# A change to a kernel

A Trainium2 kernel in Tile. Each change is traced through the code before it is run; then its result is given, and at the end why.

## The inputs

From the reference program:

~~~python
D_MODEL = 1024
BATCH = 1
SEQ = 2048
DEPTH = 1
MLSTM_HEADS = 4
MLSTM_WIDTH = 768
MLSTM_HD = MLSTM_WIDTH // MLSTM_HEADS
MLSTM_CONV = 4
GLA_HEADS = 4
GLA_WIDTH = 768
GLA_KEY_WIDTH = GLA_WIDTH // 2
GLA_DK = GLA_KEY_WIDTH // GLA_HEADS
GLA_DV = GLA_WIDTH // GLA_HEADS
GLA_GATE_RANK = 16
GLA_GATE_TAU = 16.0
S5_WIDTH = 512
S5_GROUP = 16
S5_GROUPS = S5_WIDTH // S5_GROUP
S5_STATE = 64
DT_MIN = 1e-3
DT_MAX = 1e-1
CHUNK = 64
EPS = 1e-6
IN_SIZES = (MLSTM_WIDTH, MLSTM_WIDTH, MLSTM_WIDTH, MLSTM_WIDTH, MLSTM_HEADS, MLSTM_HEADS, MLSTM_WIDTH,
            GLA_KEY_WIDTH, GLA_KEY_WIDTH, GLA_WIDTH, GLA_GATE_RANK, GLA_WIDTH,
            S5_WIDTH, S5_WIDTH,
            3 * D_MODEL)
IN_WIDTH = sum(IN_SIZES)
kernel_name = 'hybrid_mlstm_gla_s5_gated_block'
~~~

The reference program's inputs, by name, type and shape:

~~~text
x: float32 [1, 2048, 1024]
norm_w: float32 [1, 1024]
w_in: float32 [1, 1024, 10264]
mlstm_conv: float32 [1, 4, 1536]
mlstm_gate_b: float32 [1, 2, 4]
mlstm_norm: float32 [1, 768]
gla_w_alpha: float32 [1, 16, 384]
gla_b_alpha: float32 [1, 384]
gla_norm: float32 [1, 768]
s5_lam_re: float32 [1, 32, 64]
s5_lam_im: float32 [1, 32, 64]
s5_log_dt: float32 [1, 32]
s5_B_re: float32 [1, 32, 64, 16]
s5_B_im: float32 [1, 32, 64, 16]
s5_C_re: float32 [1, 32, 16, 64]
s5_C_im: float32 [1, 32, 16, 64]
s5_D: float32 [1, 512]
s5_w_glu: float32 [1, 512, 512]
w_branch_mlstm: float32 [1, 768, 1024]
w_branch_gla: float32 [1, 768, 1024]
w_branch_s5: float32 [1, 512, 1024]
w_out: float32 [1, 1024, 1024]
final_norm: float32 [1024]
~~~

## The kernel

This version passes the check below. Parts that the changes do not touch are left out, as marked.

~~~python
import math
from contextlib import ExitStack
import concourse.bass as bass
import concourse.tile as tile
from concourse import mybir
from concourse._compat import with_exitstack
F32 = mybir.dt.float32
F32R = mybir.dt.float32r
U32 = mybir.dt.uint32
AF = mybir.ActivationFunctionType
ALU = mybir.AluOpType
PSUM = bass.MemoryType.PSUM
DRAM = bass.MemoryType.DRAM
S = 2048
DM = 1024
TB = 512
NB = S // TB
CH = 128
NC = TB // CH
KD = DM // 128
EPS = 1e-6
LEVELS = (64, 32, 16, 8, 4, 2, 1)
CU, CZ = 0, 512
BV = (1024, 1432)
BQ, BK = 1816, 2200
BZ = (2584, 2968)
MA = (3352, 5272)
HP = (((0, 0, 96, 0), (1, 96, 32, 0)),
      ((1, 0, 32, 32), (1, 32, 32, 64), (2, 64, 64, 0)),
      ((2, 0, 32, 64), (3, 32, 32, 0), (3, 64, 32, 32), (3, 96, 32, 64)))
GT = 7192
SC = 0.25 * 192 ** -0.5
T8 = 8
NJ = S // T8
JB = TB // T8
GB = 4
GM = 2
B4 = 5
WB = 3
HS = 2
HB = 64
CF = 0
ORD = (1, 0, 2)
HOIST = (1, 1, 1, 1)
GH = (0, 0, 0, 0)
RB = 4
T2 = 5
YL = 6
T2B = 16
GBF = 6
VB = 6
LAG = (0, 1, 2)
MAGIC = 12582912.0
@with_exitstack
def hybrid_kernel(ctx: ExitStack, tc: tile.TileContext, a):
    nc = tc.nc
    x, w_in, out = a["x"], a["w_in"], a["out"]
    const = ctx.enter_context(tc.tile_pool(name="const", bufs=1))
    dram = ctx.enter_context(tc.tile_pool(name="dram", bufs=1, space=DRAM))
    hn_p = ctx.enter_context(tc.tile_pool(name="hn", bufs=2))
    w_p = ctx.enter_context(tc.tile_pool(name="w", bufs=2))
    psd = ctx.enter_context(tc.tile_pool(name="psd", bufs=4, space=PSUM))
    psm = ctx.enter_context(tc.tile_pool(name="psm", bufs=4, space=PSUM))
    def ld(name, shape, src=None, dt=F32):
        t = const.tile(shape, dt, name=name)
        nc.sync.dma_start(out=t, in_=a[name] if src is None else src)
        return t
    ident = ld("ident", [128, 128])
    mhalf = const.tile([128, 8], F32, name="mhalf")
    nc.gpsimd.memset(mhalf, -0.5)
    hnd = dram.tile([NB, 128, KD, 2, TB], F32, name="hnd")
    y_a = dram.tile([NB, 128, 16, TB], F32, name="y_a")
    u_d = dram.tile([T8, 32, 16, NJ], F32, name="u_d")
    y_d = dram.tile([T8, 32, 16, NJ], F32, name="y_d")
    m_d = dram.tile([NB, 4, TB], F32, name="m_d")
    z_d = dram.tile([NB, 4, 128, TB], F32, name="z_d")
    def split(hi, lo, src):
        nc.scalar.copy(out=hi, in_=src)
        nc.vector.tensor_tensor(out=lo, in0=src, in1=hi.bitcast(F32), op=ALU.subtract)
    pool_lo = [False]
    def wload(src, k, n, keep=None):
        if keep is not None and k in keep:
            return keep[k]
        raw = w_p.tile([128, 512], F32, tag="raw", name="raw", bufs=RB)
        nc.sync.dma_start(out=raw[:, 0:n], in_=src(k))
        if keep is not None:
            t = keep["pool"].tile([128, 2, 512], F32R, tag="keep", name="keep", bufs=KD)
            keep[k] = t[:, 0, :], t[:, 1, :]
            nc.scalar.copy(out=t[:, 0, :], in_=raw)
            nc.gpsimd.tensor_tensor(out=t[:, 1, :], in0=raw, in1=t[:, 0, :].bitcast(F32), op=ALU.subtract)
            return keep[k]
        hi = w_p.tile([128, 512], F32R, tag="whi", name="whi", bufs=WB)
        lo = w_p.tile([128, 512], F32R, tag="wlo", name="wlo", bufs=WB)
        if pool_lo[0] and k % 2:
            nc.scalar.copy(out=hi[:, 0:n], in_=raw[:, 0:n])
            nc.gpsimd.tensor_tensor(out=lo[:, 0:n], in0=raw[:, 0:n], in1=hi[:, 0:n].bitcast(F32), op=ALU.subtract)
        else:
            split(hi[:, 0:n], lo[:, 0:n], raw[:, 0:n])
        return hi, lo
    def dense_fm(src, nk, n, tiles, rhs, evict, keep=None):
        ps = []
        for m in range(len(tiles)):
            p = psd.tile([128, 512], F32, tag="d", name="d")
            ps.append(p)
        for k in range(nk):
            hi, lo = wload(src, k, n, keep)
            rh, rl = rhs(k)
            for m, (o, mm) in enumerate(tiles):
                nc.tensor.matmul(ps[m][0:mm, :], lhsT=hi[:, o:o + mm], rhs=rh, start=(k == 0), stop=False)
                nc.tensor.matmul(ps[m][0:mm, :], lhsT=hi[:, o:o + mm], rhs=rl, start=False, stop=False)
                nc.tensor.matmul(ps[m][0:mm, :], lhsT=lo[:, o:o + mm], rhs=rh, start=False, stop=(k == nk - 1))
        for m in range(len(tiles)):
            evict(m, ps[m])
    def dense_tm(src, nk, n, lhs, evict):
        ps = []
        for c in range(NC):
            p = psd.tile([128, 512], F32, tag="d", name="d")
            ps.append(p)
        for k in range(nk):
            hi, lo = wload(src, k, n)
            lh, ll = lhs(k)
            for c in range(NC):
                cs = slice(c * CH, (c + 1) * CH)
                nc.tensor.matmul(ps[c][:, 0:n], lhsT=lh[:, cs], rhs=hi[:, 0:n], start=(k == 0), stop=False)
                nc.tensor.matmul(ps[c][:, 0:n], lhsT=lh[:, cs], rhs=lo[:, 0:n], start=False, stop=False)
                nc.tensor.matmul(ps[c][:, 0:n], lhsT=ll[:, cs], rhs=hi[:, 0:n], start=False, stop=(k == nk - 1))
        for c in range(NC):
            evict(c, ps[c])
    def win(off, n):
        return lambda k: w_in[k * 128:(k + 1) * 128, off:off + n]
    def full(n):
        return [(i * 128, 128) for i in range(n // 128)]
    def rsqrt(dst, src, n, pool, scale):
        v = pool.tile([128, 8], F32, tag="rsq", name="rsq", bufs=4)
        nc.vector.tensor_scalar(out=v[:, 0:n], in0=src, scalar1=scale, scalar2=EPS, op0=ALU.mult, op1=ALU.add)
        nc.gpsimd.tensor_tensor(out=dst, in0=v[:, 0:n], in1=mhalf[:, 0:n], op=ALU.pow)
    mat_d = dram.tile([32 // GB, 128, GB, 3, 128], F32, name="mat_d")
    cs_d = dram.tile([32 // GB, 128, GB, 2, NJ], F32, name="cs_d")
    rho = const.tile([128, 32], F32, name="rho")
    s5_cm = tc.tile_pool(name="s5", bufs=1, side="right")
    s5 = s5_cm.__enter__()
    hn = {}
    def hn_rhs(k):
        return hn[k // 4][:, k % 4, 0, :], hn[k // 4][:, k % 4, 1, :]
    with tc.tile_pool(name="pre", bufs=2) as pre:
        nwb = pre.tile([128, DM], F32, name="nwb", bufs=1)
        hns = {}
        keep = {"pool": pre}
        def norm(b):
            hb = []
            for g in range(2):
                t = (pre if b % 2 else hn_p).tile([128, 4, 2, TB], F32R, tag="hn", name="hn", bufs=2)
                hb.append(t)
            hns[b] = hb
            for c in range(NC):
                r0 = b * TB + c * CH
                xt = pre.tile([128, DM], F32, tag="xt", name="xt", bufs=3)
                nc.sync.dma_start(out=xt, in_=x[r0:r0 + CH, :])
                if b == NB - 1 and c == 0:
                    nc.sync.dma_start(out=nwb, in_=a["norm_w"].partition_broadcast(128))
                xn = pre.tile([128, DM], F32, tag="xn", name="xn")
                ss = pre.tile([128, 1], F32, tag="ss", name="ss")
                nc.scalar.activation(out=xn, in_=xt, func=AF.Square, accum_out=ss)
                rs = pre.tile([128, 1], F32, tag="rs", name="rs")
                rsqrt(rs, ss, 1, pre, 1.0 / DM)
                nc.vector.scalar_tensor_tensor(out=xn, in0=xt, scalar=rs, in1=nwb, op0=ALU.mult, op1=ALU.mult)
                for g in range(2):
                    pt = psm.tile([128, 4, 128], F32, tag="m", name="pt")
                    for i in range(4):
                        k = g * 4 + i
                        nc.tensor.transpose(pt[:, i, :], xn[:, k * 128:(k + 1) * 128], ident)
                    split(hb[g][:, :, 0, c * CH:(c + 1) * CH], hb[g][:, :, 1, c * CH:(c + 1) * CH], pt)
        def spill(b):
            for g in range(2):
                nc.sync.dma_start(out=hnd[b, :, 4 * g:4 * g + 4], in_=hns[b][g].bitcast(F32))
        def proj_c(b, part):
            hb = hns[b]
            def rhs(k):
                return hb[k // 4][:, k % 4, 0, :], hb[k // 4][:, k % 4, 1, :]
            def ev_u(m, ps):
                us = pre.tile([128, T8, JB], F32, tag="us", name="us")
                nc.scalar.copy(out=us, in_=ps.rearrange("p (j s) -> p s j", s=T8))
                nc.sync.dma_start(
                    out=u_d[:, 8 * m:8 * m + 8, :, b * JB:(b + 1) * JB].rearrange("s g h j -> (g h) s j"), in_=us)
            def ev_z(m, ps):
                th = pre.tile([128, TB], F32, tag="th", name="th")
                nc.scalar.activation(out=th, in_=ps, func=AF.Tanh, scale=0.5)
                zt = pre.tile([128, TB], F32, tag="zt", name="zt")
                nc.vector.scalar_tensor_tensor(out=zt, in0=th, scalar=1.0, in1=ps, op0=ALU.add, op1=ALU.mult)
                nc.sync.dma_start(out=z_d[b, m], in_=zt)
            if part == 0:
                dense_fm(win(CU, 512), KD, 512, full(512), rhs, ev_u, keep)
            else:
                dense_fm(win(CZ, 512), KD, 512, full(512), rhs, ev_z)
        norm(NB - 1)
        proj_c(NB - 1, 0)
        sgn = ld("sgn", [128, 1])
        s5t = s5_setup(nc, a, s5, rho, sgn)
        for b in range(NB - 1, -1, -1):
            if b < NB - 1:
                proj_c(b, 0)
            if b:
# ... lines 203 to 206 left out
            for q in ((3 - b) * 2, (3 - b) * 2 + 1):
                s5_mats(nc, a, s5, s5t, psm, ident, mat_d, cs_d, q)
        hn.update(enumerate(hns[0]))
    s5_cm.__exit__(None, None, None)
    tl = ctx.enter_context(tc.tile_pool(name="tl", bufs=2, side="right"))
    mx = ctx.enter_context(tc.tile_pool(name="mx", bufs=2))
    gmask = const.tile([128, 7, 64], mybir.dt.uint8, name="gmask")
    gm32 = mx.tile([128, 7, 64], F32, tag="gE", name="gm32", bufs=2)
# ... lines 215 to 217 left out
    ones = const.tile([128, 1], F32, name="ones")
# ... lines 219 to 224 left out
    gb = const.tile([128, 2], F32, name="gb")
    for r in (32, 64):
        nc.sync.dma_start(out=gb[r:r + 4, :], in_=a["gate_b"])
    walpha = const.tile([128, 4, 96], F32, name="walpha")
    nc.gpsimd.memset(walpha, 0.0)
    nc.sync.dma_start(out=walpha[0:16], in_=a["w_alpha"])
    balpha = const.tile([128, 4], F32, name="balpha")
    nc.sync.dma_start(out=balpha[0:96, :], in_=a["b_alpha"])
    dskip = ld("s5_D", [128, 4])
    cst = const.tile([128, 2, 3, 193], F32, name="cst")
    nc.gpsimd.memset(cst, 0.0)
    gst = const.tile([128, 4, 192], F32, name="gst")
    nc.gpsimd.memset(gst, 0.0)
    hist = const.tile([128, 12, 3], F32, name="hist")
    nc.gpsimd.memset(hist, 0.0)
    gat = const.tile([128, TB], F32, name="gat")
    mcar = const.tile([128, 1], F32, name="mcar")
    nc.gpsimd.memset(mcar, 0.0)
    def logsig(dst, src, bias):
        t = mx.tile([128, TB + 3], F32, tag="t2k", name="ls", bufs=T2)
        v = t[0:dst.shape[0], 0:TB]
        nc.scalar.activation(out=v, in_=src, func=AF.Abs, bias=bias)
        nc.scalar.activation(out=v, in_=v, func=AF.Exp, scale=-1.0)
        nc.scalar.activation(out=v, in_=v, func=AF.Ln, bias=1.0)
        nc.vector.tensor_scalar(out=dst, in0=src, scalar1=bias, scalar2=0.0, op0=ALU.add, op1=ALU.min)
        nc.vector.tensor_tensor(out=dst, in0=dst, in1=v, op=ALU.subtract)
    def cumsum(dst, src):
        n = src.shape[0]
        for c in range(NC):
            cs = slice(c * CH, (c + 1) * CH)
            nc.vector.tensor_tensor_scan(out=dst[:, cs], data0=ones[0:n, 0:1].to_broadcast([n, CH]), data1=src[:, cs],
                                         initial=0.0, op0=ALU.mult, op1=ALU.add)
    def silu2(dst, src):
        t = mx.tile([128, TB + 3], F32, tag="t2k", name="th", bufs=T2)
        v = t[:, 0:src.shape[-1]]
        nc.scalar.activation(out=v, in_=src, func=AF.Tanh, scale=0.5)
        nc.vector.scalar_tensor_tensor(out=dst, in0=v, scalar=1.0, in1=src, op0=ALU.add, op1=ALU.mult)
    def emit_y(b, k0, c, y, nw, nw0):
        pt = psm.tile([128, 3, 128], F32, tag="m", name="pty")
        for i in range(3):
            nc.tensor.transpose(pt[:, i, :], y[:, i * 128:(i + 1) * 128], ident)
        ys = mx.tile([128, 3, CH], F32, tag="ys", name="ys")
        for i in range(3):
            nc.scalar.activation(out=ys[:, i, :], in_=pt[:, i, :], func=AF.Copy, scale=nw[:, nw0 + i:nw0 + i + 1])
        nc.sync.dma_start(out=y_a[b, :, k0 + nw0:k0 + nw0 + 3, c * CH:(c + 1) * CH], in_=ys)
    def gla_in(b):
        vts = {}
        tk = mx.tile([128, TB + 3], F32, tag="t2k", name="tkg", bufs=T2)
        tkg = tk[:, 0:TB].rearrange("p (c t) -> p c t", c=NC)
        nc.gpsimd.memset(tkg, 0.0)
        def ev_v(p):
            vt = vts[p] = []
            def ev(c, ps):
                t = mx.tile([128, 2, 193], F32, tag="v", name="v", bufs=VB)
                nc.scalar.copy(out=t[:, :, 0:192], in_=ps[:, 0:384].rearrange("p (h d) -> p h d", h=2))
                vt.append(t)
                if p == 0:
                    nc.vector.tensor_copy(out=tkg[:, c, 0:16], in_=ps[:, 384:400])
                    nc.vector.tensor_copy(out=tkg[:, c, 32:96].rearrange("p (q r) -> p q r", q=2)[:, :, 0:4],
                                          in_=ps[:, 400:408].rearrange("p (q r) -> p q r", q=2))
            return ev
        dense_tm(win(BV[0], 408), KD, 408, hn_rhs, ev_v(0))
        pt = psm.tile([128, NC, 128], F32, tag="m", name="ptk")
# ... lines 288 to 291 left out
        for p in range(2):
            for nm in "qk":
                t = mx.tile([128, 2, TB], F32, tag="b4", name="g" + nm, bufs=B4)
                qk[nm, p] = t
        def ev_qk(nm):
            def ev(m, ps):
                for h, r0, n, d0 in HP[m]:
                    o = qk[nm, h // 2][d0:d0 + n, h % 2, :]
                    if nm == "q":
                        nc.scalar.copy(out=o, in_=ps[r0:r0 + n, :])
                    else:
                        nc.scalar.activation(out=o, in_=ps[r0:r0 + n, :], func=AF.Copy, scale=96 ** -0.5)
            return ev
        dense_fm(win(BQ, 384), KD, 384, full(384), hn_rhs, ev_qk("q"))
        dense_fm(win(BK, 384), KD, 384, full(384), hn_rhs, ev_qk("k"))
        bs = []
        for p in range(2):
            lt = mx.tile([128, 2, TB], F32, tag="b4", name="glt", bufs=B4)
            ls = mx.tile([128, 2, TB], F32, tag="gE", name="gls", bufs=2)
            for j in range(2):
                h = 2 * p + j
                pa = psm.tile([128, TB], F32, tag="m", name="pa")
# ... lines 314 to 320 left out
            b2 = mx.tile([128, 2, TB], F32, tag="gb2", name="gb2", bufs=2)
# ... lines 322 to 325 left out
    def gla_pair(b, p, g_in):
# ... lines 327 to 331 left out
        def ev_g(c, ps):
            t = mx.tile([128, 384], F32, tag="g", name="g", bufs=GBF)
            silu2(t, ps[:, 0:384])
            gt.append(t)
        dense_tm(win(BZ[p], 384), KD, 384, hn_rhs, ev_g)
        A = mx.tile([128, 2, TB], F32, tag="gA", name="gA", bufs=1)
        def level(E, l, h):
            P = psm.tile([128, 2 * NC, 64], F32, tag="m", name="P")
# ... lines 340 to 358 left out
        qk2 = mx.tile([128, 2, TB], F32, tag="gE", name="qk2", bufs=2)
        nc.gpsimd.tensor_tensor(out=qk2[0:96], in0=q2[0:96], in1=k2[0:96], op=ALU.mult)
        dg = psm.tile([128, 2 * NC, 1], F32, tag="m", name="dg")
# ... lines 362 to 364 left out
        ds = mx.tile([128, 2 * NC, 1], F32, tag="ds", name="ds")
# ... lines 366 to 368 left out
        for l, h in enumerate(LEVELS):
            E = mx.tile([128, 2, TB], F32, tag="gE", name="gE", bufs=2)
            def vw(t):
                return t[0:96, :, :].rearrange("p a (n m) -> p (a n) m", m=2 * h)
            e, bb, qq, kk = vw(E), vw(b2), vw(q2), vw(k2)
            n = TB // h
            ref = bb[:, :, h - 1:h].to_broadcast([96, n, h])
            nc.gpsimd.tensor_tensor(out=e[:, :, 0:h], in0=ref, in1=bb[:, :, 0:h], op=ALU.subtract)
            nc.gpsimd.tensor_tensor(out=e[:, :, h:2 * h], in0=bb[:, :, h:2 * h], in1=ref, op=ALU.subtract)
            nc.scalar.activation(out=E[0:96], in_=E[0:96], func=AF.Exp, scale=1.0 / 16)
            nc.vector.tensor_tensor(out=e[:, :, 0:h], in0=e[:, :, 0:h], in1=kk[:, :, 0:h], op=ALU.mult)
            nc.vector.tensor_tensor(out=e[:, :, h:2 * h], in0=e[:, :, h:2 * h], in1=qq[:, :, h:2 * h], op=ALU.mult)
            level(E, l, h)
        qe = mx.tile([128, 2, TB], F32, tag="gE", name="gqe", bufs=2)
        nc.scalar.activation(out=qe[0:96], in_=b2[0:96], func=AF.Exp, scale=1.0 / 16)
        el = mx.tile([128, 2, NC], F32, tag="el", name="el")
# ... lines 385 to 387 left out
        kl = mx.tile([128, 2, TB], F32, tag="gE", name="gkl", bufs=2)
# ... lines 389 to 393 left out
        for c in range(NC):
            cs = slice(c * CH, (c + 1) * CH)
            hb = psm.tile([128, 2, 192], F32, tag="m", name="hb")
            for j in range(2):
                h = 2 * p + j
                nc.tensor.matmul(hb[:, j, :], lhsT=A[:, j, cs], rhs=vt[c][:, j, 0:192], start=True, stop=False)
                nc.tensor.matmul(hb[:, j, :], lhsT=qe[0:96, j, cs], rhs=gst[0:96, h, :], start=False, stop=True)
            pk = psm.tile([128, 2, 96], F32, tag="m", name="pk")
            for j in range(2):
                nc.tensor.transpose(pk[:, j, :], kl[0:96, j, cs], ident[0:96, 0:96])
            kt = mx.tile([128, 2, 96], F32, tag="wt", name="gkt")
            nc.scalar.copy(out=kt, in_=pk)
            su = psm.tile([128, 2, 192], F32, tag="m", name="su")
# ... lines 407 to 412 left out
            y = mx.tile([128, 384], F32, tag="y", name="y")
            ss = mx.tile([128, 2], F32, tag="ss", name="ss", bufs=4)
# ... lines 415 to 417 left out
            rs = mx.tile([128, 2], F32, tag="rs", name="rs", bufs=4)
# ... lines 419 to 424 left out
    def mlstm_gates(b):
        def cv(ap):
            return ap.rearrange("p (c t) -> p c t", c=NC)
        g1 = mx.tile([128, TB + 1], F32, tag="gE", name="g1", bufs=2)
        lf, bc, t2, mt = g1[0:4, 0:TB], g1[32:36, 0:TB], g1[64:68, 0:TB], g1[96:100, :]
        af, ai = gat[32:36, :], gat[64:68, :]
        u, M = gat[0:4, :], bc
        logsig(lf, af, gb[32:36, 1:2])
        nc.vector.tensor_scalar(out=ai, in0=ai, scalar1=gb[64:68, 0:1], scalar2=None, op0=ALU.add)
        cumsum(bc, lf)
        nc.vector.tensor_copy(out=mt[:, 0:1], in_=mcar[0:4, :])
        nc.vector.tensor_tensor_scan(out=mt[:, 1:TB + 1], data0=lf, data1=ai, initial=mcar[0:4, 0:1], op0=ALU.add, op1=ALU.max)
        nc.vector.tensor_copy(out=mcar[0:4, :], in_=mt[:, TB:TB + 1])
        nc.vector.tensor_tensor(out=u, in0=ai, in1=bc, op=ALU.subtract)
        nc.vector.tensor_tensor(out=M, in0=mt[:, 1:TB + 1], in1=bc, op=ALU.subtract)
        nc.sync.dma_start(out=m_d[b], in_=M)
        mp = cv(mt[:, 0:TB])[:, :, 0:1].to_broadcast([4, NC, CH])
        nc.vector.tensor_tensor(out=cv(t2), in0=mp, in1=cv(M), op=ALU.subtract)
        nc.scalar.activation(out=gat[32:36, :], in_=t2, func=AF.Exp)
        nc.scalar.activation(out=gat[64:68, :], in_=mt[:, 1:TB + 1], func=AF.Exp, scale=-1.0)
        ml = cv(M)[:, :, CH - 1:CH].to_broadcast([4, NC, CH])
        nc.vector.tensor_tensor(out=cv(lf), in0=cv(u), in1=ml, op=ALU.subtract)
        nc.scalar.activation(out=gat[96:100, :], in_=lf, func=AF.Exp)
        pt = psm.tile([128, NC, 128], F32, tag="m", name="ptg")
        for c in range(NC):
            nc.tensor.transpose(pt[:, c, :], gat[:, c * CH:(c + 1) * CH], ident)
        tg = mx.tile([128, NC, 4, 4], F32, tag="tg", name="tg")
        nc.vector.tensor_copy(out=tg, in_=pt.rearrange("p c (q r) -> p c q r", q=4)[:, :, :, 0:4])
        pw = psm.tile([128, NC, 4], F32, tag="m", name="pw")
        nc.tensor.matmul(pw, lhsT=ident[:, 127:128].to_broadcast([128, 128]), rhs=tg[:, :, 1, :], start=True, stop=True)
        wp = mx.tile([128, NC, 4], F32, tag="wp", name="wp")
        nc.vector.tensor_copy(out=wp, in_=pw)
        return tg, wp
    def mlstm_pair(b, p, gates):
        ma, mb, mc = (mx.tile([128, 2, TB], F32, tag="b4", name="m" + i, bufs=B4) for i in "abc")
        q3 = [ma[:, 0, :], mb[:, 0, :], mc[:, 0, :]]
        k3 = [ma[:, 1, :], mb[:, 1, :], mc[:, 1, :]]
        parts = ((0, 128, 0), (0, 64, 1)), ((0, 128, 2), (64, 128, 1))
        def ev_conv(isk):
            def ev(m, ps):
                t = (6 if isk else 0) + 3 * p + m
                raw = mx.tile([128, TB + 3], F32, tag="t2k", name="craw", bufs=T2)
                nc.vector.tensor_copy(out=raw[:, 0:3], in_=hist[:, t, :])
                nc.scalar.copy(out=raw[:, 3:TB + 3], in_=ps)
                nc.vector.tensor_copy(out=hist[:, t, :], in_=raw[:, TB:TB + 3])
                at = mx.tile([128, TB + 3], F32, tag="t2k", name="cacc", bufs=T2)
                acc = at[:, 0:TB]
                nc.vector.tensor_scalar(out=acc, in0=raw[:, 0:TB], scalar1=convw[:, t, 0:1], scalar2=None, op0=ALU.mult)
                for i in range(1, 4):
                    nc.vector.scalar_tensor_tensor(out=acc, in0=raw[:, i:TB + i], scalar=convw[:, t, i:i + 1], in1=acc,
                                                   op0=ALU.mult, op1=ALU.add)
                silu2(k3[m] if isk else q3[m], acc)
            return ev
        o0 = MA[p]
        dense_fm(win(o0, 384), KD, 384, full(384), hn_rhs, ev_conv(False))
        dense_fm(win(o0 + 384, 384), KD, 384, full(384), hn_rhs, ev_conv(True))
        vt, gt = [], []
        def ev_v(c, ps):
            t = mx.tile([128, 2, 193], F32, tag="v", name="v", bufs=VB)
            nc.scalar.copy(out=t[:, :, 0:192], in_=ps[:, 0:384].rearrange("p (h d) -> p h d", h=2))
            nc.gpsimd.memset(t[:, :, 192:193], 1.0)
            vt.append(t)
        def ev_z(c, ps):
            t = mx.tile([128, 384], F32, tag="g", name="g", bufs=GBF)
            silu2(t, ps[:, 0:384])
            gt.append(t)
        def ev_o(c, ps):
            t = mx.tile([128, TB + 3], F32, tag="t2k", name="tho", bufs=T2)
            nc.scalar.activation(out=t[:, 0:384], in_=ps[:, 0:384], func=AF.Tanh, scale=0.5)
            nc.vector.scalar_tensor_tensor(out=gt[c], in0=t[:, 0:384], scalar=1.0, in1=gt[c], op0=ALU.add, op1=ALU.mult)
        dense_tm(win(o0 + 768, 384), KD, 384, hn_rhs, ev_v)
        dense_tm(win(o0 + 1536, 384), KD, 384, hn_rhs, ev_z)
        dense_tm(win(o0 + 1152, 384), KD, 384, hn_rhs, ev_o)
        tg, wp = gates
        h0 = 2 * p
        Mm = mx.tile([128, 2, TB], F32, tag="gA", name="Mm", bufs=1)
        nc.sync.dma_start(out=Mm, in_=m_d[b, h0:h0 + 2, :].partition_broadcast(128))
        Mv = Mm.rearrange("p j (c t) -> p (j c) t", c=NC)
        nc.gpsimd.tensor_tensor(out=Mv, in0=Mv, in1=tmask.unsqueeze(1).to_broadcast([128, 2 * NC, CH]), op=ALU.add)
        wp1 = mx.tile([128, NC], F32, tag="wp1", name="wp1")
        nc.vector.tensor_copy(out=wp1[0:64, :], in_=wp[0:64, :, h0])
        nc.vector.tensor_copy(out=wp1[64:128, :], in_=wp[64:128, :, h0 + 1])
        C = cst[:, p]
        for c in range(NC):
            cs = slice(c * CH, (c + 1) * CH)
            v = vt[c]
            si = []
            for j in range(2):
                t = psm.tile([128, CH + 193], F32, tag="m", name="sp")
                si.append(t)
                for i, (r0, r1, kk) in enumerate(parts[j]):
                    nc.tensor.matmul(t[:, 0:CH], lhsT=k3[kk][r0:r1, cs], rhs=q3[kk][r0:r1, cs], start=(i == 0), stop=(i == 1))
            wt = mx.tile([128, 2, CH], F32, tag="wt", name="wt")
            for j in range(2):
                nc.scalar.activation(out=wt[:, j, :], in_=Mm[:, j, cs], func=AF.Exp, scale=-1.0,
                                     bias=tg[:, c, 0, h0 + j:h0 + j + 1])
                nc.vector.scalar_tensor_tensor(out=wt[:, j, :], in0=si[j][:, 0:CH], scalar=SC, in1=wt[:, j, :],
                                               op0=ALU.mult, op1=ALU.mult)
            ni = psm.tile([128, 2, 193], F32, tag="m", name="ni")
            for j in range(2):
                nc.tensor.matmul(ni[:, j, :], lhsT=wt[:, j, :], rhs=v[:, j, :], start=True, stop=True)
            for j in range(2):
                for i, (r0, r1, kk) in enumerate(parts[j]):
                    nc.tensor.matmul(si[j][:, CH:CH + 193], lhsT=q3[kk][r0:r1, cs], rhs=C[r0:r1, kk, :], start=(i == 0), stop=(i == 1))
            num = mx.tile([128, 2, 193], F32, tag="num", name="num")
            for j in range(2):
                nc.scalar.activation(out=num[:, j, :], in_=si[j][:, CH:CH + 193], func=AF.Copy, scale=tg[:, c, 1, h0 + j:h0 + j + 1])
            nc.vector.tensor_tensor(out=num, in0=ni, in1=num, op=ALU.add)
            pk = psm.tile([128, 384], F32, tag="m", name="pkm")
            for i in range(3):
                nc.tensor.transpose(pk[:, i * 128:(i + 1) * 128], k3[i][:, cs], ident)
            kt = mx.tile([128, 384], F32, tag="mkt", name="mkt")
            for j in range(2):
                js = slice(j * 192, (j + 1) * 192)
                nc.vector.tensor_scalar(out=kt[:, js], in0=pk[:, js], scalar1=tg[:, c, 3, h0 + j:h0 + j + 1], scalar2=SC,
                                        op0=ALU.mult, op1=ALU.mult)
            sa = psm.tile([128, 2, 193], F32, tag="m", name="sa")
            nc.tensor.matmul(sa[:, 0, :], lhsT=kt[:, 0:128], rhs=v[:, 0, :], start=True, stop=True)
            nc.tensor.matmul(sa[:, 1, :], lhsT=kt[:, 256:384], rhs=v[:, 1, :], start=True, stop=True)
            sb = psm.tile([128, 193], F32, tag="m", name="sb")
            nc.tensor.matmul(sb[0:64, :], lhsT=kt[:, 128:192], rhs=v[:, 0, :], start=True, stop=True)
            nc.tensor.matmul(sb[64:128, :], lhsT=kt[:, 192:256], rhs=v[:, 1, :], start=True, stop=True)
            for i, sc, src in ((0, wp[:, c, h0:h0 + 1], sa[:, 0, :]), (1, wp1[:, c:c + 1], sb),
                               (2, wp[:, c, h0 + 1:h0 + 2], sa[:, 1, :])):
                nc.vector.scalar_tensor_tensor(out=C[:, i, :], in0=C[:, i, :], scalar=sc, in1=src, op0=ALU.mult, op1=ALU.add)
            sm = mx.tile([128, 8, 2], F32, tag="sm", name="sm", bufs=4)
            den = num[:, :, 192]
            nc.vector.scalar_tensor_tensor(out=sm[:, 0, :], in0=den, scalar=-1.0, in1=den, op0=ALU.mult, op1=ALU.max)
            nc.vector.tensor_tensor(out=sm[:, 0, :], in0=sm[:, 0, :], in1=tg[:, c, 2, h0:h0 + 2], op=ALU.max)
            nc.vector.reciprocal(out=sm[:, 1, :], in_=sm[:, 0, :])
            bs = mx.tile([128, 2, 6], F32, tag="bs", name="bs", bufs=4)
            mv = mx.tile([128, 2, 2], F32, tag="mv", name="mv", bufs=4)
            for j in range(2):
                nc.vector.bn_stats(out=bs[:, j, :], in_=num[:, j, 0:192])
                nc.vector.bn_aggr(out=mv[:, j, :], in_=bs[:, j, :])
            nc.vector.tensor_tensor(out=sm[:, 2, :], in0=sm[:, 1, :], in1=sm[:, 1, :], op=ALU.mult)
            nc.vector.tensor_tensor(out=sm[:, 2, :], in0=sm[:, 2, :], in1=mv[:, :, 1], op=ALU.mult)
            rsqrt(sm[:, 3, :], sm[:, 2, :], 2, mx, 1.0)
            nc.vector.tensor_tensor(out=sm[:, 4, :], in0=sm[:, 3, :], in1=sm[:, 1, :], op=ALU.mult)
            nc.vector.scalar_tensor_tensor(out=sm[:, 5, :], in0=mv[:, :, 0], scalar=-1.0, in1=sm[:, 4, :], op0=ALU.mult, op1=ALU.mult)
            y = mx.tile([128, 384], F32, tag="y", name="y")
            for j in range(2):
                nc.scalar.activation(out=y[:, j * 192:(j + 1) * 192], in_=num[:, j, 0:192], func=AF.Identity,
                                     scale=sm[:, 4, j:j + 1], bias=sm[:, 5, j:j + 1])
            nc.gpsimd.tensor_tensor(out=y, in0=y, in1=gt[c], op=ALU.mult)
            emit_y(b, 0, c, y, nwa, 3 * p)
    def gate(bi, f):
        sg = []
        def ev(m, ps):
            t = tl.tile([128, TB], F32, tag="t2", name="sg", bufs=T2B)
            nc.scalar.activation(out=t, in_=ps, func=AF.Tanh, scale=0.5)
            sg.append(t)
        dense_fm(win(GT + bi * DM + f * 512, 512), KD, 512, full(512), hn_rhs, ev)
        return sg
    def branch(b, acc, bi, f, sg, yl):
        nk, k0, wb = ((6, 0, a["w_ba"]), (6, 6, a["w_bb"]), (4, 12, a["w_bc"]))[bi]
        def y_rhs(k):
            if k not in yl:
                raw = w_p.tile([128, 512], F32, tag="raw", name="yraw", bufs=RB)
                nc.sync.dma_start(out=raw, in_=y_a[b, :, k0 + k])
                t = tl.tile([128, 2, TB], F32R, tag="yl", name="yl", bufs=YL)
                nc.scalar.copy(out=t[:, 0, :], in_=raw)
                nc.gpsimd.tensor_tensor(out=t[:, 1, :], in0=raw, in1=t[:, 0, :].bitcast(F32), op=ALU.subtract)
                yl[k] = t
            return yl[k][:, 0, :], yl[k][:, 1, :]
        def ev(m, ps):
            nc.vector.scalar_tensor_tensor(out=sg[m], in0=sg[m], scalar=1.0, in1=ps, op0=ALU.add, op1=ALU.mult)
            i = 4 * f + m
            if i not in acc:
                acc[i] = sg[m]
            else:
                nc.gpsimd.tensor_tensor(out=acc[i], in0=acc[i], in1=sg[m], op=ALU.add)
        dense_fm(lambda k: wb[k * 128:(k + 1) * 128, f * 512:(f + 1) * 512], nk, 512, full(512), y_rhs, ev)
    def tail(b, mg):
        fnb = mx.tile([128, DM], F32, tag="gE", name="fnb", bufs=2)
        nc.sync.dma_start(out=fnb, in_=a["final_norm"].partition_broadcast(128))
        ot = {}
        def m_lhs(k):
            t = tl.tile([128, 2, TB], F32R, tag="yl", name="mgs", bufs=YL)
            nc.scalar.activation(out=t[:, 0, :], in_=mg[k], func=AF.Copy, scale=0.5)
            nc.vector.scalar_tensor_tensor(out=t[:, 1, :], in0=mg[k], scalar=0.5, in1=t[:, 0, :].bitcast(F32),
                                           op0=ALU.mult, op1=ALU.subtract)
            return t[:, 0, :], t[:, 1, :]
        ss = tl.tile([128, NC, 2], F32, tag="oss", name="oss")
        for f in range(2):
            def ev_o(c, ps):
                r0 = b * TB + c * CH
                t = tl.tile([128, TB], F32, tag="t2", name="ot", bufs=T2B)
                xr = mx.tile([128, TB + 3], F32, tag="t2k", name="xr", bufs=T2)[:, 0:TB]
                nc.sync.dma_start(out=xr, in_=x[r0:r0 + CH, f * 512:(f + 1) * 512])
                nc.vector.tensor_tensor(out=t, in0=ps, in1=xr, op=ALU.add)
                nc.scalar.activation(out=xr, in_=t, func=AF.Square, accum_out=ss[:, c, f:f + 1])
                ot[c, f] = t
                if f == 1:
                    s1 = tl.tile([128, 2], F32, tag="s1", name="s1", bufs=4)
                    nc.vector.tensor_tensor(out=s1[:, 0:1], in0=ss[:, c, 0:1], in1=ss[:, c, 1:2], op=ALU.add)
                    rsqrt(s1[:, 1:2], s1[:, 0:1], 1, tl, 1.0 / DM)
                    for ff in range(2):
                        nc.vector.scalar_tensor_tensor(out=ot[c, ff], in0=ot[c, ff], scalar=s1[:, 1:2],
                                                       in1=fnb[:, ff * 512:(ff + 1) * 512], op0=ALU.mult, op1=ALU.mult)
                        nc.sync.dma_start(out=out[r0:r0 + CH, ff * 512:(ff + 1) * 512], in_=ot[c, ff])
            dense_tm(lambda k: a["w_out"][k * 128:(k + 1) * 128, f * 512:(f + 1) * 512], KD, 512,
                     m_lhs, ev_o)
    nq = 32 // GM
    s5q = [s5_main(nc, a, mx, s5t, psm, mat_d, cs_d, u_d, y_d, q) for q in range(nq)]
    def s5_steps(i0, i1):
        for i in range(i0, i1):
            for st in (2, 1, 0):
                if 0 <= i - LAG[st] < nq:
                    next(s5q[i - LAG[st]])
    def start(b):
        if b:
            for g in range(2):
                t = hn_p.tile([128, 4, 2, TB], F32R, tag="hn", name="hn", bufs=2)
                for i in range(0, 4, HS):
                    k = 4 * g + i
                    nc.sync.dma_start(out=t[:, i:i + HS].bitcast(F32), in_=hnd[b, :, k:k + HS])
                hn[g] = t
        return gla_in(b)
    gi = start(0)
    n5 = nq + LAG[2]
    for b in range(NB):
        pool_lo[0] = True
        if not (b and GH[b - 1]):
            gla_pair(b, 0, gi)
        gla_pair(b, 1, gi)
        if b and CF == 3:
            c_final(nc, a, mx, tl, b, dskip, u_d, y_d, z_d, y_a, dense_fm, split, full)
        tg = mlstm_gates(b)
        mlstm_pair(b, 0, tg)
        if b and CF == 4:
            c_final(nc, a, mx, tl, b, dskip, u_d, y_d, z_d, y_a, dense_fm, split, full)
        mlstm_pair(b, 1, tg)
        if b and CF == 5:
            c_final(nc, a, mx, tl, b, dskip, u_d, y_d, z_d, y_a, dense_fm, split, full)
        pool_lo[0] = False
        acc = {}
        for i, bi in enumerate((1, 0, 2) if b == 0 else ORD):
            sg = [gate(bi, f) for f in range(2)]
            if i == 2 and HOIST[b] == 0 and b + 1 < NB:
                gi = start(b + 1)
            if bi == (2 if b == 0 else CF):
                c_final(nc, a, mx, tl, b, dskip, u_d, y_d, z_d, y_a, dense_fm, split, full)
            if i == 2 and HOIST[b] == 1 and b + 1 < NB:
                gi = start(b + 1)
            yl = {}
            for f in range(2):
                branch(b, acc, bi, f, sg[f], yl)
                if b == 0 and bi < 2:
                    j = 2 * i + f
                    s5_steps(j * n5 // 4, (j + 1) * n5 // 4)
        if HOIST[b] == 2 and b + 1 < NB:
            gi = start(b + 1)
        if GH[b] and b + 1 < NB:
            gla_pair(b + 1, 0, gi)
        tail(b, acc)
        if HOIST[b] == 3 and b + 1 < NB:
            gi = start(b + 1)
def s5_setup(nc, a, s5, rho, sgn):
    lre = s5.tile([128, 32], F32, name="lre")
    lim = s5.tile([128, 32], F32, name="lim")
    ldt = s5.tile([128, 32], F32, name="ldt")
    nc.sync.dma_start(out=lre, in_=a["lam_re"])
    nc.sync.dma_start(out=lim, in_=a["lam_im"])
    nc.sync.dma_start(out=ldt, in_=a["log_dt"].partition_broadcast(128))
    V = nc.vector
    n_t = [0]
    def new():
        n_t[0] += 1
        t = s5.tile([128, 32], F32, name=f"s5c{n_t[0]}", tag=f"s5c{n_t[0]}")
        return t
    def tt(x, y, op):
        t = new()
        V.tensor_tensor(out=t, in0=x, in1=y, op=op)
        return t
    def ts(x, s1, op0, s2=None, op1=None, t=None):
        t = new() if t is None else t
        if s2 is None:
            V.tensor_scalar(out=t, in0=x, scalar1=s1, scalar2=None, op0=op0)
        else:
            V.tensor_scalar(out=t, in0=x, scalar1=s1, scalar2=s2, op0=op0, op1=op1)
        return t
    M, A_, SB = ALU.mult, ALU.add, ALU.subtract
    lr = ts(lre, -1e-4, ALU.min)
    nc.scalar.activation(out=ldt, in_=ldt, func=AF.Exp)
    mag = tt(lr, ldt, M)
    nc.scalar.activation(out=mag, in_=mag, func=AF.Exp)
    th = tt(lim, ldt, M)
    n = ts(th, 2.0 / math.pi, M)
    n = ts(n, MAGIC, A_, t=n)
    n = ts(n, MAGIC, SB, t=n)
    r = new()
    prev = th
    for pp in (1.5703125, 4.837512969970703125e-4, 7.54978995489188216e-8):
        V.scalar_tensor_tensor(out=r, in0=n, scalar=-pp, in1=prev, op0=M, op1=A_)
        prev = r
    z = tt(r, r, M)
    sp = ts(z, -1.9515295891e-4, M, 8.3321608736e-3, A_)
    V.tensor_tensor(out=sp, in0=sp, in1=z, op=M)
    ts(sp, -1.6666654611e-1, A_, t=sp)
    V.tensor_tensor(out=sp, in0=sp, in1=z, op=M)
    V.tensor_tensor(out=sp, in0=sp, in1=r, op=M)
    V.tensor_tensor(out=sp, in0=sp, in1=r, op=A_)
# ... lines 728 to 775 left out
def s5_mats(nc, a, s5, t, psm, ident, mat_d, cs_d, q):
    G = nc.gpsimd
    V = nc.vector
    M, A_, SB = ALU.mult, ALU.add, ALU.subtract
    gs = slice(q * GB, (q + 1) * GB)
    def bc(ap, shape):
        for _ in range(len(shape) - 2):
            ap = ap.unsqueeze(len(ap.shape))
        return ap.to_broadcast(shape)
    raw = s5.tile([128, 4, GB, 16], F32, tag="raw5", name="raw5")
    nc.sync.dma_start(out=raw[:, 0:2], in_=a["s5_B"][:, :, gs, :])
    nc.sync.dma_start(out=raw[:, 2:4], in_=a["s5_C"][:, :, gs, :])
    P = s5.tile([128, GB, 2, T8 + 1, 16], F32, tag="P5", name="P5")
    W = s5.tile([128, GB, 2, T8, 16], F32, tag="W5", name="W5")
    ma = s5.tile([128, GB, 2, 16], F32, tag="ma5", name="ma5")
    mb = s5.tile([128, GB, 2, 16], F32, tag="mb5", name="mb5")
# ... lines 792 to 794 left out
    def step(dst, src, re, im):
        sh = [128, GB, 2, 16]
        G.tensor_tensor(out=ma, in0=src, in1=bc(t[re][:, gs], sh), op=M)
        G.tensor_tensor(out=mb, in0=src, in1=bc(t[im][:, gs], sh), op=M)
        G.tensor_tensor(out=dst[:, :, 0, :], in0=ma[:, :, 0, :], in1=mb[:, :, 1, :], op=A_)
        G.tensor_tensor(out=dst[:, :, 1, :], in0=ma[:, :, 1, :], in1=mb[:, :, 0, :], op=SB)
# ... lines 801 to 805 left out
    CS = s5.tile([128, GB, 2, NJ], F32, tag="CS5", name="CS5")
    tm = s5.tile([128, 2, GB, 2, NJ // 2], F32, tag="tm5", name="tm5")
# ... lines 808 to 810 left out
    en = s5.tile([128, GB, 2], F32, tag="en5", name="en5")
    e2 = s5.tile([128, GB, 2], F32, tag="e25", name="e25")
# ... lines 813 to 825 left out
    mt = s5.tile([128, GB, 3, 128], F32, tag="mt5", name="mt5")
    pt = psm.tile([128, GB, 128], F32, tag="m", name="pt5")
# ... lines 828 to 830 left out
    pk = psm.tile([128, GB, 128], F32, tag="m", name="pk5")
    for g in range(GB):
        nc.tensor.matmul(pk[0:16, g, :], lhsT=W[:, g, 0, T8 - 1, :], rhs=P[:, g, 0, 0:T8, :], start=True, stop=True)
    ka = s5.tile([16, GB, 128], F32, tag="ka5", name="ka5")
# ... lines 835 to 840 left out
def s5_main(nc, a, mx, t, psm, mat_d, cs_d, u_d, y_d, q):
    V = nc.vector
    M, A_, SB = ALU.mult, ALU.add, ALU.subtract
    qq, g0 = divmod(q * GM, GB)
    def half(t, i):
        return t[:, i, :].rearrange("p (g j) -> p g j", g=GM)
    mt = {}
    for g in range(GM):
        mt[g] = mx.tile([128, 3, 128], F32, tag="g", name="mt", bufs=GBF)
        nc.sync.dma_start(out=mt[g], in_=mat_d[qq, :, g0 + g])
    CS = mx.tile([128, GM, 2, NJ], F32, tag="b4", name="CS", bufs=B4)
    nc.sync.dma_start(out=CS, in_=cs_d[qq, :, g0:g0 + GM])
    uz = mx.tile([128, 2, GM * NJ], F32, tag=("gb2", "gE")[q % 2], name="uz5", bufs=2)
    ut, zs = half(uz, 0), half(uz, 1)
    for g in range(GM):
        nc.sync.dma_start(out=ut[:, g, :], in_=u_d[:, q * GM + g])
    co, si = CS[:, :, 0, :], CS[:, :, 1, :]
    def rot(o, sw, src_ps, src, sign):
        nc.scalar.dma_start(out=sw[0:64], in_=src[64:128])
        nc.scalar.dma_start(out=sw[64:128], in_=src[0:64])
        nc.gpsimd.tensor_tensor(out=sw, in0=sw, in1=si, op=M)
        V.tensor_tensor(out=o, in0=src_ps, in1=co, op=M)
        V.tensor_tensor(out=o, in0=o, in1=sw, op=sign)
    yield
    zp = psm.tile([128, GM, NJ], F32, tag="m", name="zp")
# ... lines 866 to 868 left out
    ra = mx.tile([128, 2, GM * NJ], F32, tag=("gA", "b4", "b4")[q % 3], name="ra5", bufs=(1, B4, B4)[q % 3])
# ... lines 870 to 877 left out
    yp = psm.tile([128, GM, NJ], F32, tag="m", name="yp")
# ... lines 879 to 881 left out
    t4 = mx.tile([128, TB + 3], F32, tag="t2k", name="y5", bufs=T2)
    yt = t4[:, 0:TB].rearrange("p (g j) -> p g j", g=GM)
    nc.scalar.copy(out=yt, in_=yp)
    for g in range(GM):
        nc.sync.dma_start(out=y_d[:, q * GM + g], in_=yt[:, g, :])
    yield
def c_final(nc, a, mx, tl, b, dskip, u_d, y_d, z_d, y_a, dense_fm, split, full):
    V = nc.vector
    yg, yr = {}, {}
    js = slice(b * JB, (b + 1) * JB)
    def tmp(name):
        t = mx.tile([128, TB + 3], F32, tag="t2k", name=name, bufs=T2)
        return t[:, 0:TB]
    for i in range(4):
        yt = tmp("yt").rearrange("p (s j) -> p s j", s=T8)
        ut = tmp("ut").rearrange("p (s j) -> p s j", s=T8)
        nc.sync.dma_start(out=yt, in_=y_d[:, 8 * i:8 * i + 8, :, js].rearrange("s g h j -> (g h) s j"))
        nc.sync.dma_start(out=ut, in_=u_d[:, 8 * i:8 * i + 8, :, js].rearrange("s g h j -> (g h) s j"))
        V.scalar_tensor_tensor(out=yt, in0=ut, scalar=dskip[:, i:i + 1], in1=yt, op0=ALU.mult, op1=ALU.add)
        nc.scalar.activation(out=ut, in_=yt, func=AF.Square)
        V.tensor_scalar(out=ut, in0=ut, scalar1=0.044715, scalar2=1.0, op0=ALU.mult, op1=ALU.add)
        V.tensor_tensor(out=ut, in0=ut, in1=yt, op=ALU.mult)
        nc.scalar.activation(out=ut, in_=ut, func=AF.Tanh, scale=math.sqrt(2.0 / math.pi))
        if i % 2 == 0:
            g2 = mx.tile([128, 2, TB], F32, tag="gE", name="yg", bufs=2)
        g = g2[:, i % 2, :]
        V.scalar_tensor_tensor(out=g.rearrange("p (j s) -> p s j", s=T8), in0=ut, scalar=1.0, in1=yt, op0=ALU.add, op1=ALU.mult)
        r = tl.tile([128, 2, TB], F32R, tag="yl", name="yr", bufs=YL)
        split(r[:, 0, :], r[:, 1, :], g)
        yg[i], yr[i] = g, r
    def ev(m, ps):
        th = tmp("thc")
        nc.scalar.activation(out=th, in_=ps, func=AF.Tanh, scale=0.25)
        V.scalar_tensor_tensor(out=th, in0=th, scalar=1.0, in1=yg[m], op0=ALU.add, op1=ALU.mult)
        zt = tmp("ztc")
        nc.sync.dma_start(out=zt, in_=z_d[b, m])
        V.scalar_tensor_tensor(out=th, in0=th, scalar=0.125, in1=zt, op0=ALU.mult, op1=ALU.mult)
        nc.sync.dma_start(out=y_a[b, :, 12 + m], in_=th)
    dense_fm(lambda k: a["w_glu"][k * 128:(k + 1) * 128, :], 4, 512, full(512), lambda k: (yr[k][:, 0, :], yr[k][:, 1, :]), ev)
_INS = ['x', 'norm_w', 'w_in', 'mlstm_conv', 'mlstm_gate_b', 'mlstm_norm', 'gla_w_alpha', 'gla_b_alpha',
        'gla_norm', 's5_lam_re', 's5_lam_im', 's5_log_dt', 's5_B_re', 's5_B_im', 's5_C_re', 's5_C_im', 's5_D',
        's5_w_glu', 'w_branch_mlstm', 'w_branch_gla', 'w_branch_s5', 'w_out', 'final_norm']
_OUTS = [((1, 2048, 1024), 'float32')]
def _layout(inp):
    import numpy as np
    g = {n: np.asarray(inp[n])[0] if n != 'final_norm' else np.asarray(inp[n]) for n in _INS}
    w = g['w_in']
    cols = [w[:, 6168:7192]]
# ... lines 930 to 942 left out
    def dup(t):
        return np.concatenate([t, t], axis=0)
    d['lam_re'] = dup(g['s5_lam_re'].T)
    d['lam_im'] = dup(g['s5_lam_im'].T)
    d['log_dt'] = g['s5_log_dt']
    br, bi = g['s5_B_re'].transpose(1, 0, 2), g['s5_B_im'].transpose(1, 0, 2)
    cr, ci = g['s5_C_re'].transpose(2, 0, 1), g['s5_C_im'].transpose(2, 0, 1)
    d['s5_B'] = np.stack([np.concatenate([br, bi], 0), np.concatenate([bi, br], 0)], axis=1)
    d['s5_C'] = np.stack([np.concatenate([cr, ci], 0), np.concatenate([ci, cr], 0)], axis=1)
    d['s5_D'] = g['s5_D'].reshape(4, 128).T
# ... lines 953 to 967 left out
def kernel(**inputs):
# ... lines 969 to 975 left out
    for name, arr in _layout(inputs).items():
        arrays[f"in_{name}_dram"] = arr
        args[name] = nc.dram_tensor(f"in_{name}_dram", arr.shape, _mybir.dt.from_np(arr.dtype), kind="ExternalInput").ap()
    for i, (shape, dtype) in enumerate(_OUTS):
        dt = _mybir.dt.from_np(_np.dtype(dtype))
        o = nc.dram_tensor(f"out_{i}_dram", shape, dt, kind="ExternalOutput").ap()
# ... lines 982 to 988 left out
~~~

## The check

Each version is built for the chip and then run in the instruction-level simulator with its race detector on. The run must end, and the outputs must be finite and agree with the reference within bounds. A version can fail by a data race, a semaphore race, a deadlock, NaN or inf, wrong values, a read of memory that it has not written, or a refusal by the build. The simulator fills memory that was never written with NaN and refuses most reads of bytes that still belong to an earlier tile. Tile gives a tile its slot at its first write; tiles of one tag take their slots in the order in which the code first writes them, while other ready work may be reordered; a deadlock over slots is found when the kernel is built.

## Change 1, to the kernel above

~~~diff
--- before.py
+++ after.py
@@ -37,13 +37,14 @@
 GM = 2
 B4 = 5
 WB = 3
-HS = 2
+HS = 4
+S5P = (0, 2, 4, 6, 9, 13, 18)
 HB = 64
 CF = 0
 ORD = (1, 0, 2)
-HOIST = (1, 1, 1, 1)
+HOIST = (1, 2, 2, 1)
 GH = (0, 0, 0, 0)
-RB = 4
+RB = 5
 T2 = 5
 YL = 6
 T2B = 16
@@ -59,8 +60,8 @@
     dram = ctx.enter_context(tc.tile_pool(name="dram", bufs=1, space=DRAM))
     hn_p = ctx.enter_context(tc.tile_pool(name="hn", bufs=2))
     w_p = ctx.enter_context(tc.tile_pool(name="w", bufs=2))
-    psd = ctx.enter_context(tc.tile_pool(name="psd", bufs=4, space=PSUM))
-    psm = ctx.enter_context(tc.tile_pool(name="psm", bufs=4, space=PSUM))
+    psd = ctx.enter_context(tc.tile_pool(name="psd", bufs=5, space=PSUM))
+    psm = ctx.enter_context(tc.tile_pool(name="psm", bufs=3, space=PSUM))
     def ld(name, shape, src=None, dt=F32):
         t = const.tile(shape, dt, name=name)
         nc.sync.dma_start(out=t, in_=a[name] if src is None else src)
@@ -154,7 +155,7 @@
             hns[b] = hb
             for c in range(NC):
                 r0 = b * TB + c * CH
-                xt = pre.tile([128, DM], F32, tag="xt", name="xt", bufs=3)
+                xt = pre.tile([128, DM], F32, tag="xt", name="xt")
                 nc.sync.dma_start(out=xt, in_=x[r0:r0 + CH, :])
                 if b == NB - 1 and c == 0:
                     nc.sync.dma_start(out=nwb, in_=a["norm_w"].partition_broadcast(128))
@@ -512,8 +513,10 @@
             for j in range(2):
                 t = psm.tile([128, CH + 193], F32, tag="m", name="sp")
                 si.append(t)
-                for i, (r0, r1, kk) in enumerate(parts[j]):
-                    nc.tensor.matmul(t[:, 0:CH], lhsT=k3[kk][r0:r1, cs], rhs=q3[kk][r0:r1, cs], start=(i == 0), stop=(i == 1))
+            for i in range(2):
+                for j in range(2):
+                    r0, r1, kk = parts[j][i]
+                    nc.tensor.matmul(si[j][:, 0:CH], lhsT=k3[kk][r0:r1, cs], rhs=q3[kk][r0:r1, cs], start=(i == 0), stop=(i == 1))
             wt = mx.tile([128, 2, CH], F32, tag="wt", name="wt")
             for j in range(2):
                 nc.scalar.activation(out=wt[:, j, :], in_=Mm[:, j, cs], func=AF.Exp, scale=-1.0,
@@ -523,8 +526,9 @@
             ni = psm.tile([128, 2, 193], F32, tag="m", name="ni")
             for j in range(2):
                 nc.tensor.matmul(ni[:, j, :], lhsT=wt[:, j, :], rhs=v[:, j, :], start=True, stop=True)
-            for j in range(2):
-                for i, (r0, r1, kk) in enumerate(parts[j]):
+            for i in range(2):
+                for j in range(2):
+                    r0, r1, kk = parts[j][i]
                     nc.tensor.matmul(si[j][:, CH:CH + 193], lhsT=q3[kk][r0:r1, cs], rhs=C[r0:r1, kk, :], start=(i == 0), stop=(i == 1))
             num = mx.tile([128, 2, 193], F32, tag="num", name="num")
             for j in range(2):
@@ -651,10 +655,16 @@
         if b and CF == 3:
             c_final(nc, a, mx, tl, b, dskip, u_d, y_d, z_d, y_a, dense_fm, split, full)
         tg = mlstm_gates(b)
+        if b == 0:
+            s5_steps(0, S5P[0])
         mlstm_pair(b, 0, tg)
+        if b == 0:
+            s5_steps(S5P[0], S5P[1])
         if b and CF == 4:
             c_final(nc, a, mx, tl, b, dskip, u_d, y_d, z_d, y_a, dense_fm, split, full)
         mlstm_pair(b, 1, tg)
+        if b == 0:
+            s5_steps(S5P[1], S5P[2])
         if b and CF == 5:
             c_final(nc, a, mx, tl, b, dskip, u_d, y_d, z_d, y_a, dense_fm, split, full)
         pool_lo[0] = False
@@ -670,9 +680,8 @@
             yl = {}
             for f in range(2):
                 branch(b, acc, bi, f, sg[f], yl)
-                if b == 0 and bi < 2:
-                    j = 2 * i + f
-                    s5_steps(j * n5 // 4, (j + 1) * n5 // 4)
+                if b == 0 and i < 2:
+                    s5_steps(S5P[2 + 2 * i + f], S5P[3 + 2 * i + f])
         if HOIST[b] == 2 and b + 1 < NB:
             gi = start(b + 1)
         if GH[b] and b + 1 < NB:
~~~

### Trace

1. The diff in order.
   - `HS` 2 to 4: `start` loads each `hn` tile with one DMA.
   - `S5P` is a new tuple.
   - `HOIST` becomes (1, 2, 2, 1): `start(b+1)` moves for b = 1, 2.
   - `RB` 4 to 5: tag `raw` gains a slot of 2048 bytes per partition.
   - `psd` goes from 4 to 5 banks, `psm` from 4 to 3.
   - `xt` goes from 3 to 2 slots (pool default).
   - The score matmuls and the `C` matmuls in `mlstm_pair` swap their i and j loops.
   - `s5_steps` calls are added around the two mLSTM pairs of b = 0; the calls after `branch` take bounds from `S5P`.

2. `HS`: `range(0, 4, 4)` gives i = 0 only, and `t[:, 0:4]` receives `hnd[b, :, k:k + 4]` for k = 0 and 4. All eight k are loaded and shapes agree.

3. `HOIST`: does an early or late `start` replace `hn` while it is still needed? For b = 1, 2 it now follows all gates and branches. `tail` reads `mg`, `x`, `w_out` and `fnb`, never `hn`. `gi` is assigned before the next trip's `gla_pair`. b = 0 still hoists at i == 2, after the last `gate`. This closes.

4. Space: 5 + 3 = 8 PSUM banks, which the Trainium skill gives as the whole of PSUM (PSUM page). In SBUF, `xt` gives back 4096 bytes during `pre` while `raw` adds 2048. After `pre` the 2048 bytes are a net gain, and the total cannot be formed because lines are left out. Growth is small.

5. Three `m` banks: in an mLSTM chunk `si[0]`, `si[1]` and `ni` are live together, which is three. `pk` waits for the `num` activation reading `si[0]`, which needs only those tiles. `sa` and `sb` follow on `si[1]` and `ni`, both read by then. In `gla_pair`, `hb`, `pk`, `su` are also three at most in the printed lines. `dense_fm` needs 4 of the 5 `d` banks. No cycle arises from the bank counts alone.

6. Interleaved groups: i = 0 issues `start=True` for `si[0]` and `si[1]`, then i = 1 adds rows 0:64 to `si[0]` and rows 64:128 to `si[1]`. Does one start clear the other's bits? By the PSUM page a start clears only its own bank, and the two tiles occupy two banks. The two half-row matmuls sit in different row tiles, but write different banks. The `C` matmuls start a new group in columns 128:321 (1284 bytes, within 2048) after the score group has ended, and its data is not cleared. Values are unchanged.

7. Step coverage: `n5 = 16 + 2 = 18`. The ranges are (0,0), (0,2), (2,4), (4,6), (6,9), (9,13), (13,18). They cover 0..17 once, and for b = 0 `i < 2` selects bi = 1 and 0. `c_final` at i = 2 comes after all of them. `s5_steps` and `s5q` are defined before the loop. Coverage closes.

8. Which tiles does `s5_steps(0, 2)` leave open before `mlstm_pair(0, 1)`? At i = 0, q0 runs stage 0. At i = 1, q0 runs stage 1, then q1 runs stage 0. Stage 0 ends at the printed `yield` before `zp`. Open afterwards:
   - `g`: `mt` of q0 (2) and q1 (2).
   - `b4`: `CS` of q1.
   - `gb2`/`gE`: one `uz` each.
   - `gA`: `ra` of q0, since `("gA", "b4", "b4")[0]` with bufs 1.

   `b4` then takes `ma`, `mb`, `mc`: 1 + 3 = 4, under `B4` = 5, which fits.

9. Where is the second yield of `s5_main`? Each generator gets three `next` calls and two yields are printed, so one lies in the left-out lines. `ra` is created after `zp`, in front of eight left-out lines, and `yp` follows. Three rotating places for `ra` make sense if it lives from stage 1 into stage 2. This placement is an inference, and the exact line is not printed. The mt tiles of q1 are certainly unread until i = 2, because stage 0 holds only loads.

10. Tag `g` in `mlstm_pair(0, 1)`: `ev_z` wants four tiles `gt` with `bufs=GBF`, 6. Four are held by `mt`, so `gt[0]` and `gt[1]` get slots. `gt[2]` needs `mt` of q0 released. If its last reader is the `yp` matmul, that reader stands in `s5_steps(2, 4)`, in code after the pair.

11. Can that `yp` matmul be scheduled earlier? `yp` is of tag `m`, and its first write must follow the first writes of the pair's own `m` tiles, the `pty` of every chunk among them. `pty` of chunk 2 reads `y`, multiplied by `gt[2]`. So `gt[2]` waits for `mt`, `mt` for `yp`, `yp` for `pty`, `pty` for `gt[2]`: a closed ring.

12. Tag `gA` gives the same ring independently. `Mm` of pair 1 has `bufs=1` and follows `ra` of q0. Its DMA cannot write until `ra` is released, which needs `yp` of stage 2. The `wt` activation reads `Mm`, and `ni` (tag `m`) reads `wt`. `yp` cannot take a bank before `ni`. In the version before, the S5 steps ran only between branches and gates, whose tiles use `raw`, `whi`, `wlo`, `yl`, `t2` and `d`, so no such user of `g` or `gA` stood between two stages.

13. The remaining calls: after `s5_steps(2, 4)` only gates, branches and S5 stages follow until S5 ends, so no further mLSTM tile meets an open generator. `xt` with 2 slots only waits for its own reader in the previous trips.

14. Weighing: coverage, accumulation groups and bank counts hold. The slot rings over `gA` and `g` around `mlstm_pair(0, 1)` hold on every schedule, provided that the hidden yield lies before `yp`; the rotation of `ra` tags points there. The forecast is a deadlock over slots found at build. The residual doubt is the unseen yield.

Verdict before the run: it deadlocks (chance of passing: 12 in 100).

### Result

The version deadlocked.

~~~text
DeadlockException: Deadlock detected!
Tile hn_9054 (needed by I-9055, InstDMACopy from kernel.py::645) is waiting for a slot of tag 'hn' (without tag= or offset=, a tile's tag is its name) of pool 'hn' (bufs=2); all of that tag's slots are held by hn_1885, hn_1886.
Tile uz5_7463 (needed by I-7464, InstDMACopy from kernel.py::865) is waiting for a slot of tag 'gb2' of pool 'mx' (bufs=2); all of that tag's slots are held by uz5_5791, uz5_6935.
Tile uz5_7498 (needed by I-7499, InstDMACopy from kernel.py::865) is waiting for a slot of tag 'gE' of pool 'mx' (bufs=2); all of that tag's slots are held by uz5_5817, uz5_6970.
Tile g_6457 (needed by I-6460, InstTensorScalarPtr from kernel.py::262) is waiting for a slot of tag 'g' (without tag= or offset=, a tile's tag is its name) of pool 'mx' (bufs=6); all of that tag's slots are held by g_6449, g_6453, mt_5785, mt_5787, mt_5811, mt_5813.
Tile whi_6525 (needed by I-6527, InstTensorCopy from kernel.py::96) is waiting for a slot of tag 'whi' (without tag= or offset=, a tile's tag is its name) of pool 'w' (bufs=3); all of that tag's slots are held by whi_6471, whi_6489, whi_6507.
Tile d_6468 (needed by I-6484, InstMatmult from kernel.py::125) is waiting for a slot of tag 'd' (without tag= or offset=, a tile's tag is its name) of pool 'psd' (bufs=5); all of that tag's slots are held by d_6303, d_6304, d_6465, d_6466, d_6467.
Tile raw_6977 (needed by I-6978, InstDMACopy from kernel.py::86) is waiting for a slot of tag 'raw' (without tag= or offset=, a tile's tag is its name) of pool 'w' (bufs=5); all of that tag's slots are held by raw_6523, raw_6541, raw_6559, raw_6577, raw_6595.
Tile wt_6841 (needed by I-6842, InstActivation from kernel.py::522) is waiting for a slot of tag 'wt' (without tag= or offset=, a tile's tag is its name) of pool 'mx' (bufs=2); all of that tag's slots are held by wt_6705, wt_6773.
If the tiles on a line above must be live at the same time, raise bufs= for their tag or give some of them another tag.
[cut]
~~~

## Trying a fix

Steps 10 to 12 found it: g_6457 waits on tag g, whose 6 slots are g_6449, g_6453 and mt_5785, mt_5787, mt_5811, mt_5813. The repair must close every generator before `mlstm_pair(b, 1, tg)`; `S5P[1]` at 0 frees `g` and `gA` together and keeps all calls.

~~~diff
--- before.py
+++ after.py
@@ -39,5 +39,5 @@
 WB = 3
 HS = 4
-S5P = (0, 2, 4, 6, 9, 13, 18)
+S5P = (0, 0, 4, 6, 9, 13, 18)
 HB = 64
 CF = 0
~~~

Steps 0 to 3 now run after both pairs, so no `mt` or `ra` is open while `gt` and `Mm` need slots. The ranges still cover 0 to 17 once. Between later stages only gates and branches stand, with other tags, as in the passing version. Left as risks: three `m` banks in the left-out lines of `gla_pair`, the 2048 bytes more for `raw`, and the moved `start`. The first two depend on unseen code, but look sound. Chance of passing: 84 in 100.

The patched version passed the check.

The run confirms that the build orders the patched version and that its values agree; it was not run on a chip. The patch cures the fault but gives up S5 work between the mLSTM pairs. "keeps all calls" is true of the text only: `s5_steps(0, 0)` does nothing. "must close every generator" is too strong: two open `mt` and four `gt` fit six slots. "frees `g` and `gA` together" is false of `gA`: the message shows `wt` tiles written, so `Mm` had its slot. "Steps 10 to 12 found it" holds of steps 10 and 11 only.

## Why change 1 failed

The rule that decides is the check's: tiles of one tag are first written in code order, and a slot comes free only after the last use of its tile. The last use of the four `mt` tiles stands in the call after the pair, likely in the stage that makes `yp`.

The stall spreads sooner than step 11 has it. With two `gt` tiles missing, two sums of `ev_z` likely stay in `d` banks, and the `ev_o` projection cannot get its four out of five. Then `gt[0]` is never finished, and not even chunk 0 reaches its `pty`. `yp` has tag `m` and must follow those tiles, so `mt` is never freed. The lines that read `mt` are left out, so this last link is inferred.

Of `g` and `gA`, the ring needs only `g`, and closes over the `m` tiles. For tag `gA` the first write of a `wt` tile reads `Mm`, and two such tiles of this pair were written, so `Mm` was not waiting.

Before the change no S5 step stood between mLSTM pairs; all ran after `branch` calls. With `S5P[1]` at 0 the first stage again follows `mlstm_pair(0, 1)`.

On a chip. The build stops while the instructions are being ordered, so no program exists and nothing reaches a chip.

The trace in hindsight. The forecast of a deadlock was right. Step 10 decided it, and the patched version, which moves only the first two S5 steps behind the pair, bears it out.

Step 12 is false in "Tag `gA` gives the same ring independently": `Mm` already had the only `gA` slot. For the same reason step 8's open "`ra` of q0" was not holding that slot (it had been released or was not yet written; the left-out lines decide which), and step 9's guess that `ra` "lives from stage 1 into stage 2" fails for q0. Steps 8, 9 and 12 leaned on left-out lines. Step 14 repeats the error where it says that the rings over `gA` and `g` hold on every schedule; only the one over `g` is borne out.

Step 11's link is valid, but the jam likely came sooner, at the `d` banks. The held `mt` and `uz5` tiles settle that q0 was still open.

To carry over. When generator stages are moved around a block that uses the same tags, add the tiles left open at the yield to those the block keeps live, tag by tag, and check whether the releasing stage needs a slot, of any tag, that it can take only after the block's own tiles.
